# Recurrence preparation: four-step decay products built in place in F, a separate output buffer, a smaller T, and staggered early steps for the second active head

A Trainium2 kernel in Tile, reviewed for correctness before it was run.

## The reference

~~~python
import jax, jax.numpy as jnp
from jax import lax
import numpy as np
D_MODEL = 1024
BATCH = 1
SEQ = 1024
DEPTH = 2
N_MIXERS = 2
N_A_LAYERS = (DEPTH + 1) // 2
N_B_LAYERS = DEPTH // 2
HGRN_EXPAND = 128
HGRN_HEADS = D_MODEL // HGRN_EXPAND
HGRN_HEAD_K = HGRN_EXPAND
HGRN_HEAD_V = D_MODEL // HGRN_HEADS
HGRN_CHUNK = 32
CONV_WIDTH = 31
D_FF = 4 * D_MODEL
DEEPNORM_ALPHA = (2.0 * DEPTH) ** 0.25
DEEPNORM_BETA = (8.0 * DEPTH) ** -0.25
LN_EPS = 1e-5
RMS_EPS = 1e-6
GATE_EPS = 1e-6
kernel_name = "hgrn2_conformer_interleaved_deepnorm"
def layer_norm(x, g, b):
    x32 = x.astype(jnp.float32)
    mu = jnp.mean(x32, axis=-1, keepdims=True)
    var = jnp.mean(jnp.square(x32 - mu), axis=-1, keepdims=True)
    y = (x32 - mu) * lax.rsqrt(var + LN_EPS) * g.astype(jnp.float32) + b.astype(jnp.float32)
    return y.astype(x.dtype)
def chunkwise_gated_recurrence(q, k, v, b):
    C = q.shape[-2]
    causal = jnp.tril(jnp.ones((C, C), dtype=bool))[:, :, None]
    def step(S, inp):
        qc, kc, vc, bc = inp
        diff = bc[..., :, None, :] - bc[..., None, :, :]
        decay = jnp.where(causal, jnp.exp(jnp.where(causal, diff, 0.0)), 0.0)
        scores = jnp.einsum('bhtd,bhsd,bhtsd->bhts', qc, kc, decay)
        o = (jnp.einsum('bhts,bhsv->bhtv', scores, vc)
             + jnp.einsum('bhtd,bhdv->bhtv', qc * jnp.exp(bc), S))
        b_last = bc[..., -1:, :]
        S = (jnp.exp(b_last)[..., 0, :, None] * S
             + jnp.einsum('bhsd,bhsv->bhdv', kc * jnp.exp(b_last - bc), vc))
        return S, o
    S0 = jnp.zeros(q.shape[1:3] + (q.shape[-1], v.shape[-1]), jnp.float32)
    _, o = lax.scan(step, S0, (q, k, v, b))
    return o
def hgrn2_mixer(h, w_in, lb, norm_g, w_out):
    B_, S_, D = h.shape
    H, dk, dv, C = HGRN_HEADS, HGRN_HEAD_K, HGRN_HEAD_V, HGRN_CHUNK
    nC = S_ // C
    proj = h @ w_in
    q, fz, v, g = jnp.split(proj, 4, axis=-1)
    q = jax.nn.silu(q.astype(jnp.float32))
    lb32 = lb.astype(jnp.float32)
    f = lb32 + (1.0 - lb32) * jax.nn.sigmoid(fz.astype(jnp.float32))
    log_f = jnp.log(jnp.maximum(f, GATE_EPS))
    k = 1.0 - f
    def to_chunks(t, d):
        return t.astype(jnp.float32).reshape(B_, nC, C, H, d).transpose(1, 0, 3, 2, 4)
    qc, kc, vc = to_chunks(q, dk), to_chunks(k, dk), to_chunks(v, dv)
    bc = jnp.cumsum(to_chunks(log_f, dk), axis=-2)
    o = chunkwise_gated_recurrence(qc, kc, vc, bc)
    o = o.transpose(1, 0, 3, 2, 4).reshape(B_, S_, H, dv)
    o = o * lax.rsqrt(jnp.mean(jnp.square(o), axis=-1, keepdims=True) + RMS_EPS)
    o = o * norm_g.astype(jnp.float32).reshape(H, dv)
    o = o.reshape(B_, S_, D) * jax.nn.silu(g.astype(jnp.float32))
    return o.astype(h.dtype) @ w_out
def conformer_conv_mixer(h, w_pw1, b_pw1, w_dw, b_dw, ln_g, ln_b, w_pw2, b_pw2):
    u = h @ w_pw1 + b_pw1
    a, gate = jnp.split(u, 2, axis=-1)
    u = a * jax.nn.sigmoid(gate)
    u = lax.conv_general_dilated(
        u, w_dw[:, None, :].astype(u.dtype), window_strides=(1,), padding=[(CONV_WIDTH - 1, 0)],
        dimension_numbers=('NWC', 'WIO', 'NWC'), feature_group_count=D_MODEL) + b_dw
    u = jax.nn.silu(layer_norm(u, ln_g, ln_b))
    return u @ w_pw2 + b_pw2
def setup_inputs(seed: int = 0) -> dict:
    key = jax.random.key(seed)
    ks = jax.random.split(key, 20)
    D, F, K = D_MODEL, D_FF, CONV_WIDTH
    beta = DEEPNORM_BETA
    def nrm(k, shape, scale):
        return jax.random.normal(k, shape, jnp.float32) * scale
    x = nrm(ks[0], (BATCH, SEQ, D), 1.0)
    ln_mix_g = 1.0 + nrm(ks[1], (DEPTH, D), 0.02)
    ln_mix_b = nrm(ks[2], (DEPTH, D), 0.02)
    ln_ffn_g = 1.0 + nrm(ks[3], (DEPTH, D), 0.02)
    ln_ffn_b = nrm(ks[4], (DEPTH, D), 0.02)
    ffn_w1 = nrm(ks[5], (DEPTH, D, F), D ** -0.5 * beta)
    ffn_w2 = nrm(ks[6], (DEPTH, F, D), F ** -0.5 * beta)
    col_scale = jnp.concatenate([jnp.ones((2 * D,), jnp.float32), jnp.full((D,), beta, jnp.float32),
                                 jnp.ones((D,), jnp.float32)])
    a_w_in = nrm(ks[7], (N_A_LAYERS, D, 4 * D), D ** -0.5) * col_scale
    a_lb_logits = nrm(ks[8], (N_A_LAYERS, D), 0.5)
    a_norm_g = 1.0 + nrm(ks[9], (N_A_LAYERS, D), 0.02)
    a_w_out = nrm(ks[10], (N_A_LAYERS, D, D), D ** -0.5 * beta)
    b_w_pw1 = nrm(ks[11], (N_B_LAYERS, D, 2 * D), D ** -0.5)
    b_b_pw1 = nrm(ks[12], (N_B_LAYERS, 2 * D), 0.02)
    b_w_dw = nrm(ks[13], (N_B_LAYERS, K, D), K ** -0.5)
    b_b_dw = nrm(ks[14], (N_B_LAYERS, D), 0.02)
    b_ln_g = 1.0 + nrm(ks[15], (N_B_LAYERS, D), 0.02)
    b_ln_b = nrm(ks[16], (N_B_LAYERS, D), 0.02)
    b_w_pw2 = nrm(ks[17], (N_B_LAYERS, D, D), D ** -0.5 * beta)
    b_b_pw2 = nrm(ks[18], (N_B_LAYERS, D), 0.02)
    return {"x": x, "ln_mix_g": ln_mix_g, "ln_mix_b": ln_mix_b, "ln_ffn_g": ln_ffn_g, "ln_ffn_b": ln_ffn_b,
            "ffn_w1": ffn_w1, "ffn_w2": ffn_w2,
            "a_w_in": a_w_in, "a_lb_logits": a_lb_logits, "a_norm_g": a_norm_g, "a_w_out": a_w_out,
            "b_w_pw1": b_w_pw1, "b_b_pw1": b_b_pw1, "b_w_dw": b_w_dw, "b_b_dw": b_b_dw,
            "b_ln_g": b_ln_g, "b_ln_b": b_ln_b, "b_w_pw2": b_w_pw2, "b_b_pw2": b_b_pw2}
def reference(x, ln_mix_g, ln_mix_b, ln_ffn_g, ln_ffn_b, ffn_w1, ffn_w2,
              a_w_in, a_lb_logits, a_norm_g, a_w_out,
              b_w_pw1, b_b_pw1, b_w_dw, b_b_dw, b_ln_g, b_ln_b, b_w_pw2, b_b_pw2):
    lb_soft = jax.nn.softmax(a_lb_logits.astype(jnp.float32), axis=0)
    lb_all = jnp.cumsum(lb_soft, axis=0) - lb_soft[0]
    for i in range(DEPTH):
        j = i // N_MIXERS
        if i % N_MIXERS == 0:
            mix = hgrn2_mixer(x, a_w_in[j], lb_all[j], a_norm_g[j], a_w_out[j])
        else:
            mix = conformer_conv_mixer(x, b_w_pw1[j], b_b_pw1[j], b_w_dw[j], b_b_dw[j],
                                       b_ln_g[j], b_ln_b[j], b_w_pw2[j], b_b_pw2[j])
        x = layer_norm(DEEPNORM_ALPHA * x + mix, ln_mix_g[i], ln_mix_b[i])
        ff = jnp.square(jax.nn.relu(x @ ffn_w1[i])) @ ffn_w2[i]
        x = layer_norm(DEEPNORM_ALPHA * x + ff, ln_ffn_g[i], ln_ffn_b[i])
    return x
_drawn_inputs = setup_inputs
def setup_inputs(seed=0):
    import zlib
    import numpy as np
    out = dict(_drawn_inputs(seed))
    spreads = {}
    factors = {'a_norm_g': 8.0,
     'b_b_pw1': 8.0,
     'b_b_dw': 7.133,
     'b_ln_g': 8.0,
     'b_ln_b': 8.0,
     'b_b_pw2': 4.16}
    for name, (base, spread) in spreads.items():
        noise = np.random.default_rng([zlib.crc32(name.encode()), seed]).standard_normal(out[name].shape)
        drawn = base * np.exp(spread * noise) if base else spread * noise
        out[name] = __import__('jax').numpy.asarray(drawn.astype(out[name].dtype))
    for name, factor in factors.items():
        out[name] = (out[name] * factor).astype(out[name].dtype)
    return out
~~~

## The kernel before

This version passed the check below.

Parts that the change does not touch are left out, as marked.

~~~python
from contextlib import ExitStack
from math import prod
import concourse.bass as bass
import concourse.tile as tile
from concourse import mybir
from concourse.masks import make_identity
F32 = mybir.dt.float32
F32R = mybir.dt.float32r
I32 = mybir.dt.int32
AF = mybir.ActivationFunctionType
ALU = mybir.AluOpType
PSUM = bass.MemoryType.PSUM
P = 128
D = 1024
S = 1024
KB = D // P
H = 8
HT = 512
NTB = HT // P
TAPS = 31
PAD = TAPS - 1
NFC = 8
ALPHA = 4.0 ** 0.25
LN_EPS = 1e-5
RMS_EPS = 1e-6
GATE_EPS = 1e-6
QSCALE = 2.0**-30
NRM, LB, BPW1, BDW, CLG, CLB, TAP = 0, 8, 16, 32, 40, 48, 56
NPAR = TAP + KB * TAPS
KBYTES = 220
PAIRS = [("q", 0), ("q", 1), ("q", 2), ("q", 3), ("g", 0), ("q", 4), ("q", 5), ("q", 6), ("g", 1), ("q", 7), ("g", 2), ("g", 3)]
NPOOL = 12
SEQ = "P00 P01 P02 P03 P04 P05 P06 P07 P10 P11 P12 P13 N0 P14 F0 P15 S0 P16 P17 UA0 UA1 UA2 UA3 UA4 N1 UA5 F1 UA6 S1 UA7 UB0 UB1 UB2 UB3 UB4 UB5 UB6 UB7"
ORDER = (1, 2, 6, 5, 7, 3, 4)
# ... lines 35 to 40 left out
class Slots:
# ... lines 42 to 50 left out
    def load(self, pieces=1):
# ... lines 52 to 59 left out
        if self.behind:
            self.nc.gpsimd.tensor_copy(out=raw[:, :1], in_=self.behind.pop())
        step = 1024 // pieces
        for i in range(pieces):
            c = slice(i * step, (i + 1) * step)
            self.nc.sync.dma_start(out=raw[:, c], in_=src[:, c])
            self.split(slot, raw, c)
            yield
        self.count(slot)
    def count(self, slot):
        if self.spare:
            self.made += 1
            if self.made in self.when and self.made * self.rate // 8 > (self.made - 1) * self.rate // 8:
                self.spare(slot[:, 1, :1].bitcast(F32))
    def ahead(self, n):
        while self.todo and len(self.queue) < n:
            for _ in self.load():
                pass
# ... lines 78 to 81 left out
class Forms(Slots):
# ... lines 83 to 90 left out
    def add(self, x, y, out=None):
        out = self.sums() if out is None else out
        self.vector.tensor_tensor(out=out, in0=x, in1=y, op=ALU.add)
        return out
# ... lines 95 to 115 left out
    def ahead(self, n):
        while self.todo and len(self.queue) < n:
            units = self.todo[0]
            if isinstance(units[0], tuple):
                units = self.todo[0] = [self.unit(*u) for u in units]
            if all([next(u, units) is None for u in units]):
                continue
            self.todo.pop(0)
# ... lines 124 to 132 left out
WAIT = object()
class Background:
# ... lines 135 to 137 left out
    def pump(self):
        now = self.pe[0] - self.margin
        while True:
            busy = False
            for jobs, clock in ((self.pooled, self.pool), (self.jobs, self.dve)):
                if jobs and clock[0] < now and not (self.hold and clock is self.pool):
                    busy |= self.step(jobs)
            if not busy:
                break
        for clock in (self.pool, self.dve):
            clock[0] = max(clock[0], now)
    @staticmethod
    def step(jobs):
        at = next(jobs[0], jobs)
        if at is jobs:
            jobs.pop(0)
        return at is not WAIT
    def flush(self, job):
        for jobs in (self.pooled, self.jobs):
            while job in jobs:
                self.step(jobs)
    def chore(self):
        if self.chores:
# ... lines 161 to 172 left out
def body(ctx, tc, d, out):
    nc = tc.nc
    cst = ctx.enter_context(tc.tile_pool(name="cst", bufs=1))
    stat = ctx.enter_context(tc.tile_pool(name="stat", bufs=4))
    dram = ctx.enter_context(tc.tile_pool(name="dram", bufs=1, space=bass.MemoryType.DRAM))
    space = ctx.enter_context(tc.tile_pool(name="space", bufs=1)).ring(KBYTES * 1024)
    banks = ctx.enter_context(tc.tile_pool(name="ps", bufs=1, space=PSUM)).tile([P, 8, HT], F32, name="ps")
    edge = [0]
    def view(kb, shape, dt=F32, name="t"):
        at, top = int(kb * 1024), KBYTES * 1024
        if at < edge[0]:
            if edge[0] < top:
                space.tile([P, (top - edge[0]) // 4], F32, name="gap")
            edge[0] = 0
        if at > edge[0]:
            space.tile([P, (at - edge[0]) // 4], F32, name="gap")
        edge[0] = at + (prod(shape) + 7) // 8 * 32
        return space.tile([P, *shape], dt, name=name)
# ... lines 191 to 200 left out
    class Room:
        def __init__(self, parts, want):
            self.rings = {}
            parts = [list(p) for p in parts]
            for name, (shape, n, *dt) in sorted(want.items(), key=lambda w: -prod(w[1][0])):
                kb, at = (prod(shape) + 7) // 8 / 32, []
                for _ in range(n):
                    part = next(p for p in parts if p[1] - p[0] >= kb)
                    at.append(part[0])
                    part[0] += kb
# ... lines 211 to 222 left out
    def product(ps, parts, start=True):
        n = len(parts)
        for i, ((lh, ll), (rh, rl)) in enumerate(parts):
            tensor.matmul(ps, lh, rh, start=start and i == 0, stop=False, skip_group_check=not start)
            tensor.matmul(ps, lh, rl, start=False, stop=False, skip_group_check=not start)
            tensor.matmul(ps, ll, rh, start=False, stop=i == n - 1, skip_group_check=not start)
        bg.chore()
        bg.pump()
# ... lines 231 to 248 left out
    par = cst.tile([P, NPAR], F32, name="par")
    ident = cst.tile([P, P], F32, name="ident")
    wide_t, rows = (HT,), (NTB, P)
    XF, VS, VO = {}, {}, {}
    x00, x10, x01, x11, t6 = [view(kb, (4, HT), F32, "xr") for kb in run(112, 5, 8)]
    a0, a1, a2, a3, s5 = [view(kb, (2, 1024), F32, "vr") for kb in run(152, 5, 8)]
    vd = [[dram.tile([P, NTB, HT], F32, name=f"vd{m}{n}") for n in range(2)] for m in range(2)]
# ... lines 256 to 261 left out
    def tick(n=1):
        for _ in range(n):
            ticks[0] += 1
            for at, job in [w for w in waiting if w[0] <= ticks[0]]:
                waiting.remove((at, job))
                job()
    sums = {}
    def block_sums(name, layer, c, after=None, gap=0):
        t = sums[name, layer, c] = dram.tile([4, P, 1024], F32, name=f"sum_{name}{layer}{c}")
        v, w = t.rearrange("a p n -> p a n"), d[name][layer, c].rearrange("a p n -> p a n")
        queue = nc.sync if after is not None else nc.gpsimd
        if after is not None:
            nc.sync.dma_start(out=t[0:4:2, 0, 0:1], in_=after)
        queue.dma_start(out=v[:, 0:2], in_=w[:, 0:4:2])
# ... lines 276 to 293 left out
    def outs_v(i):
        VO[i] = [view({1: 64, 6: 144, 5: 112, 4: 136}[i] + 2 * t, wide_t, F32, "vo") for t in range(NTB)]
    def cut_x(i, raw, ks=range(4)):
        if i not in XF:
            form_x(i)
        for k in ks:
# ... lines 300 to 312 left out
    def v_out(i, t):
# ... lines 314 to 318 left out
        if i == 4:
            nc.scalar.activation(o, ps, AF.Copy, scale=-1.0)
        elif i == 7:
            vector.scalar_tensor_tensor(out=o, in0=o, scalar=-1.0, in1=ps, op0=ALU.mult, op1=ALU.subtract)
# ... lines 323 to 352 left out
    nhalf = cst.tile([P, 8], F32, name="nhalf")
    nc.gpsimd.memset(nhalf, -0.5)
    qs = cst.tile([P, 1], F32, name="qs")
# ... lines 356 to 387 left out
    sm = cst.tile([P, 4, H], F32, name="sm")
    lb, oml, nrm = cst.tile([P, H], F32, name="lb"), cst.tile([P, H], F32, name="oml"), cst.tile([P, H], F32, name="nrm")
# ... lines 390 to 403 left out
    od = [[dram.tile([P, HT], F32, name=f"od{h}{n}") for n in range(2)] for h in range(H)]
    zd = [dram.tile([P, H, HT], F32, name=f"zd{n}") for n in range(2)]
    fs = ring((152, 156, 128, 132), (2, HT), "fs", F32R)
    free = [view(kb, wide_t, F32, "pr") for kb in run(112, 5, 2)]
    total = view(122, wide_t, F32, "total")
    made, blocks_of, at_block, at_form = [], {}, [0], [0]
    def load_block():
        p, b = divmod(at_block[0], 4)
        if p < len(PAIRS) and free:
            at_block[0] += 1
            raw = blocks_of[p, b] = free.pop(0)
            nc.sync.dma_start(out=raw, in_=d["wp"][p, b])
    def make_form(wait=1):
# ... lines 417 to 423 left out
        def plus(out, x, y):
            vector.tensor_tensor(out=out, in0=x, in1=y, op=ALU.add)
        raw = total if i == 6 else b[{1: 0, 2: 1, 5: 2, 7: 0, 3: 1, 4: 3}[i]]
        if i == 6:
            plus(total, b[0], b[3])
            plus(b[1], b[1], total)
        elif i == 5:
            plus(b[2], b[2], b[3])
        def low():
            vector.tensor_tensor(out=lo, in0=raw, in1=hi.bitcast(F32), op=ALU.subtract)
            if i == 2:
                plus(b[0], b[0], b[2])
            if i in (5, 7, 3, 4):
                free.append(raw)
                load_block()
        def high():
            nc.scalar.copy(out=hi, in_=raw)
            later(wait, low)
        later(wait if i in (6, 5) else 0, high)
    level_ps, out_ps = (banks[:, k : k + 2].rearrange("p k (a b) -> p (k a) b", b=P) for k in (3, 5))
    state_ps = banks[:, 7].rearrange("p (a b) -> p a b", b=P)
    qk, gates, vts = {}, {}, {}
    def mul(o, a, b):
        vector.tensor_tensor(out=o, in0=a, in1=b, op=ALU.mult)
    def cutout(t, at, dims):
        return bass.AP(tensor=t.tensor, offset=t.offset + at, ap=[t.ap[0], *dims])
    def load_values(i, at=None):
        h, half = divmod(i, 2)
        vts[i] = vs() if at is None else at
        nc.sync.dma_start(out=vts[i], in_=vd[h // 4][half][:, :, h % 4 * P : (h % 4 + 1) * P])
    def recurrence(h):
        B = qk[h]
        Q, K = B[:, 0], B[:, 1]
        n2 = 2 * HT
        F, T = p1("f"), p1("T")
        totals = {1: F}
        at = 0
        for n in (2, 4, 8, 16, 32, 64, 128):
            totals[n] = T[:, at : at + n2 // n]
            at += n2 // n
        def total(n):
            t = totals[n].rearrange("p (b s) -> p s b", s=2)
            mul(totals[2 * n], t[:, 0], t[:, 1])
        def scale(n):
            nb = n2 // (2 * n)
            o = cutout(Q, n, [[n2 - n, 2], [2 * n, nb], [1, n]])
            mul(o, o, cutout(totals[n], 0, [[1, 2], [2, nb], [0, n]]))
        def levels(i, a, b):
            for s in range(0, n2, 32):
                c, r = divmod(s, P)
                tensor.matmul(level_ps[r : r + 32, c, 32 * i : 32 * i + 32], a[:, s : s + 32], b[:, s : s + 32], start=True, stop=True)
        def put(i):
            near = mask[:, i : i + 1, :].to_broadcast([P, 2 * NTB, 32]).bitcast(I32)
            vector.copy_predicated(blocks, near, level_ps[:, :, 32 * i : 32 * i + 32])
        def lay(r):
            nc.scalar.copy(out=A[r : r + 32, :, r : r + 32], in_=blocks[r : r + 32])
        def far(r):
            nc.scalar.copy(out=A[r : r + 32, :, r + 32 :], in_=level_ps[r : r + 32, :, r + 32 :])
        vector.tensor_scalar(out=F, in0=K, scalar1=GATE_EPS, scalar2=None, op0=ALU.max)
        mul(Q, Q, F)
        total(1)
        later(1, lambda: nc.scalar.activation(K, K, AF.Identity, bias=qs, scale=-QSCALE))
        yield
        scale(1)
        yield
        total(2)
        scale(2)
        yield
        rt, kd = p1("rt"), p1("kd")
        other, mine = [[n2 - 4, 2], [8, P], [1, 4]], [[n2 + 4, 2], [8, P], [1, 4]]
        total(4)
        vector.reciprocal(rt, totals[4])
        nc.scalar.copy(out=cutout(kd, 4, other), in_=cutout(B, 4, other))
        yield
        mul(cutout(kd, 0, mine), cutout(B, 0, mine), cutout(rt, 0, [[1, 2], [2, P], [0, 4]]))
        scale(4)
        yield
        total(8)
        yield
        levels(1, K, Q)
        total(16)
        later(1, lambda: (scale(8), put(1)))
        yield
        levels(0, kd[:, 1], kd[:, 0])
        total(32)
        later(1, lambda: put(0))
        yield
        if h == H - 1:
            load_values(2 * h, F[:, :HT].rearrange("p (a b) -> p a b", a=NTB))
        levels(2, K, Q)
        total(64)
        later(1, lambda: (scale(16), put(2)))
        yield
        for n in (32, 64):
            for s in range(0, n2, 2 * n):
                c, r = divmod(s, P)
                tensor.matmul(level_ps[r : r + n, c, r + n : r + 2 * n], K[:, s : s + n], Q[:, s + n : s + 2 * n], start=True, stop=True)
            if n == 32:
                later(1, lambda: scale(32))
                later(2, lambda: [lay(r) for r in range(0, P, 32)])
                yield
        dec = p1("dec")
        later(1, lambda: (scale(64), vector.tensor_copy(out=dec, in_=totals[P])))
        later(2, lambda: [far(r) for r in range(0, P - 32, 32)])
        yield
        yield
        nk = 2 * NTB - 1
        for c in range(nk):
            tensor.transpose(out_ps[:, c, :], K[:, c * P : (c + 1) * P], ident)
        kt = p1("kt")
        later(1, lambda: nc.scalar.copy(out=kt[:, :nk], in_=out_ps[:, :nk]))
        if h == H - 1:
            load_values(2 * h + 1, F[:, HT:].rearrange("p (a b) -> p a b", a=NTB))
        yield
        o, on = F.rearrange("p (a b) -> p a b", b=P), kt.rearrange("p a b -> p (a b)")
        ready, states = set(), [None]
        def settle(half):
            ss = stat.tile([P, 2, 4], F32, tag="ss", name="ss")
            cs = range(half * NTB, half * NTB + NTB)
            for c in cs:
                nc.scalar.activation(o[:, c], out_ps[:, c, :], AF.Square, scale=1.0 / QSCALE, accum_out=ss[:, 0, c % NTB : c % NTB + 1])
            nc.gpsimd.tensor_scalar(out=ss[:, 1], in0=ss[:, 0], scalar1=1.0 / P, scalar2=RMS_EPS, op0=ALU.mult, op1=ALU.add)
            power_m_half(ss[:, 0], ss[:, 1], 4)
            def rest():
                for c in cs:
                    nc.scalar.activation(o[:, c], out_ps[:, c, :], AF.Copy, scale=ss[:, 0, c % NTB : c % NTB + 1])
                ready.add(half)
            later(3, rest)
        def give(half):
            while half not in ready:
                tick()
            part, cs = slice(half * HT, (half + 1) * HT), slice(half * NTB, half * NTB + NTB)
            for c in range(half * NTB, half * NTB + NTB):
                tensor.transpose(out_ps[:, c, :], o[:, c], ident)
            def end():
                nc.scalar.activation(on[:, part], out_ps[:, cs].rearrange("p a b -> p (a b)"), AF.Copy, scale=nrm[:, h : h + 1])
                if h == H - 1:
                    lastly[half] = on[:, part]
                    done[h, half] = ticks[0]
                else:
                    later(2, store)
            def store():
                nc.sync.dma_start(out=od[h][half], in_=on[:, part])
                done[h, half] = ticks[0]
            later(1, end)
        def values(c):
            return vts[2 * h + c // NTB][:, c % NTB]
        def outer(cs):
            for c in cs:
                tensor.matmul(state_ps[:, c % NTB], kt[:, c, :], values(c), start=True, stop=True)
        def chain(cs):
            for c in cs:
                new = p1("state")
                if c == 0:
                    vector.tensor_copy(out=new, in_=state_ps[:, 0])
# ... lines 579 to 602 left out
    lastly, done, stored = {}, {}, {}
    recs, active, pace, alone = [], [], [0.0, 0.0], [False]
    LAG = 9
    def take():
        at = owners["at"] % 4
        owners["at"] += 1
        assert owners.get(at) not in gates, owners[at]
        owners[at] = None
        return p1("t"), at
    owners = {"at": 0}
    def silu(out, t, then):
        sg = p1("sq")
        nc.scalar.activation(sg, t, AF.Sigmoid)
        later(2, lambda: (mul(out, t, sg), then()))
    def evacuate(p, i, st, ps):
        kind, j = PAIRS[p]
# ... lines 619 to 624 left out
        if i in (1, 6, 5):
            st[i] = take()
            nc.scalar.copy(out=st[i][0], in_=ps)
            return
        if kind == "q" and j not in qk:
            qk[j] = p1("qk")
        part = slice(n * HT, (n + 1) * HT)
        def gated_key(src, scale):
            K = qk[j][:, 1, part]
            nc.scalar.activation(K, src, AF.Sigmoid, scale=scale)
            nc.scalar.activation(K, K, AF.Identity, bias=lb[:, j : j + 1], scale=oml[:, j : j + 1])
        if i == 4:
            if kind == "q":
                gated_key(ps, -1.0)
                return
            t, at = take()
            sg = p1("sq")
            nc.scalar.activation(sg, ps, AF.Sigmoid, scale=-1.0)
            later(2, lambda: (vector.scalar_tensor_tensor(out=t, in0=ps, scalar=-1.0, in1=sg, op0=ALU.mult, op1=ALU.mult), gate(t, at)()))
            return
        t, at = st[{2: 1, 7: 5, 3: 6}[i]]
        if i == 7:
            vector.scalar_tensor_tensor(out=t, in0=t, scalar=-1.0, in1=ps, op0=ALU.mult, op1=ALU.subtract)
        else:
            vector.tensor_tensor(out=t, in0=t, in1=ps, op=ALU.add)
        if kind == "g":
            later(1, lambda: silu(t, t, gate(t, at)))
        elif m == 0:
            later(1, lambda: silu(qk[j][:, 0, part], t, lambda: None))
        else:
            later(1, lambda: gated_key(t, 1.0))
    turn_of = {"z": 0, "a": 1, "b": 2}
    def pair_product(p, i, f, st):
        ps = banks[:, st["banks"]["a" if i == 2 else "b" if i in (5, 3) else "z"]]
        for k in range(4):
            (lh, ll), (rh, rl) = two(f, slice(k * P, (k + 1) * P)), two(XF[i], k)
            group = {"skip_group_check": i not in (1, 2, 5)}
            tensor.matmul(ps, lh, rh, start=i in (1, 2, 5) and k == 0, stop=False, **group)
            tensor.matmul(ps, lh, rl, start=False, stop=False, **group)
            tensor.matmul(ps, ll, rh, start=False, stop=k == 3, **group)
            if k == 3:
                later(1 if p == len(PAIRS) - 1 and i in (3, 4) else 3, lambda: evacuate(p, i, st, ps))
            slot()
    def step():
        if recs and (not active or len(active) == 1 and active[0][2] >= LAG):
            active.append([recs[0], recurrence(recs.pop(0)), 0])
        if not active:
            return False
        if not (len(active) == 1 and active[0][0] == H - 1 and active[0][2] >= LAG):
            alone[0] = not alone[0]
            if alone[0]:
                return True
        for one in list(active):
            one[2] += 1
            print('STEP',one[0],one[2],ticks[0])
            if next(one[1], one) is one:
                active.remove(one)
        return True
    def slot():
        tick()
        gate_turn()
        pace[0] += pace[1]
        if pace[0] >= 1:
            pace[0] = pace[0] - 1 if step() else 0.0
    to_load, loaded, to_gate = [], [], []
    def gate_turn():
        now = ticks[0]
        if to_load and len(loaded) < 2 and done.get(to_load[0], now) <= now - 7:
            at = to_load.pop(0)
            u = p1("u")
            nc.sync.dma_start(out=u, in_=od[at[0]][at[1]])
            loaded.append((at, u, now))
        if loaded and loaded[0][0] in gates and loaded[0][2] <= now - 9:
            (h, half), u, _ = loaded.pop(0)
            g = gates.pop((h, half))
            mul(g, u, g)
            def store():
                nc.sync.dma_start(out=zd[half][:, h, :], in_=g)
                stored[h, half] = ticks[0]
            later(2, store)
    oT, ws = [None, None], [[None] * 4, [None] * 4]
    def part_in(hi, lo, src):
        nc.scalar.copy(out=hi, in_=src)
        later(2, lambda: vector.tensor_tensor(out=lo, in0=src, in1=hi.bitcast(F32), op=ALU.subtract))
    staged = {}
    def fetch(n, kb):
        for i in range(4):
            staged[n, i] = view(kb + 4 * i, (1024,), F32, "raw")
            nc.sync.dma_start(out=staged[n, i], in_=d["wout"][n, i])
    def split_w(n, i, kb):
# ... lines 715 to 723 left out
        o = oT[half][0]
        part_in(o[:, 0, h : h + 2], o[:, 1, h : h + 2], staged[half][h // 2])
    sixth = {}
    def bring(half):
        assert not loaded and not to_load and done[H - 2, half] <= ticks[0] - 4
        sixth[half] = p1("u")
        nc.sync.dma_start(out=sixth[half], in_=od[H - 2][half])
    def last_in(h, half, u):
        g = gates.pop((h, half))
        mul(u, u, g)
        later(1, lambda: part_in(oT[half][0][:, 0, h], oT[half][0][:, 1, h], u))
    def seam():
        plan = [
            (5, lambda: fetch(0, 0)), (15, lambda: split_w(0, 0, 136)), (17, lambda: split_w(0, 1, 144)), (19, lambda: split_w(0, 3, 120)),
            (21, lambda: split_w(0, 2, 152)), (13, lambda: heads_in(0, 0, 4, 32)), (19, lambda: heads_in(0, 4, 6, 32)),
            (24, lambda: split_heads(0, 0)), (26, lambda: split_heads(0, 2)), (29, lambda: split_heads(0, 4)),
            (16, lambda: bring(0)), (17, lambda: bring(1)), (27, lambda: last_in(H - 2, 0, sixth[0])), (36, lambda: last_in(H - 1, 0, lastly[0])),
            (21, lambda: heads_in(1, 0, 6, 64)), (38, lambda: split_heads(1, 0)), (41, lambda: split_heads(1, 2)), (44, lambda: split_heads(1, 4)),
            (25, lambda: fetch(1, 80)), (39, lambda: split_w(1, 0, 112)), (42, lambda: split_w(1, 1, 128)),
            (45, lambda: split_w(1, 2, 96)), (47, lambda: split_w(1, 3, 104)),
            (43, lambda: last_in(H - 2, 1, sixth[1])), (46, lambda: last_in(H - 1, 1, lastly[1])),
        ]
        for n, job in plan:
            later(n, job)
    for _ in range(5):
        load_block()
    v_products(3, [lambda: cut_v(4, a3), make_form, make_form])
    v_products(4, [make_form])
    fs.views.append(view(160, (2, HT), F32R, "fs"))
    two_t, chunks = (2 * HT,), (2 * NTB, P)
    p1 = Room(
        ((144, 152), (164, 172), (136, 144), (172, KBYTES)),
        {
            "qk": ((2, 2 * HT), 3), "kd": ((2, 2 * HT), 1), "at": (chunks, 1), "f": (two_t, 1), "T": (two_t, 1), "kt": (chunks, 1), "t": (wide_t, 4),
            "sq": (wide_t, 2), "u": (wide_t, 2), "mask": ((3, 32), 1), "blocks": ((2 * NTB, 32), 1), "rt": ((2 * P,), 1), "state": ((P,), 8), "dec": ((2 * NTB,), 2),
        },
    )
    vs = ring((124, 126), rows, "v")
    mask = p1("mask")
    A, blocks = p1("at"), p1("blocks")
    nc.sync.dma_start(out=mask, in_=d["mask"])
    nc.gpsimd.memset(A, 0.0)
    nc.gpsimd.memset(blocks, 0.0)
    for i in range(2):
        load_values(i)
    make_form()
    tick(4)
    for p, (kind, j) in enumerate(PAIRS):
        st = {"banks": dict(turn_of)}
        turn_of = {"z": turn_of["a"], "a": turn_of["b"], "b": turn_of["z"]}
        print('PAIR',p,ticks[0])
        pace[1] = 0.0 if p == 0 else 0.6 if p < 3 else 0.5
        if kind == "g" and p < len(PAIRS) - 1:
            to_load += [(2 * j, 0), (2 * j + 1, 1), (2 * j, 1), (2 * j + 1, 0)]
        if p == len(PAIRS) - 1:
            seam()
        for i in ORDER:
            if kind == "q" and i == 2:
                while any(a[0] <= j - 3 for a in active) or recs and recs[0] <= j - 3:
                    tick()
                    step()
            pair_product(p, i, made.pop(0), st)
            later(2, make_form)
            if (7 * p + ORDER.index(i)) % 6 == 1 and len(to_sum) > 4:
                block_sums(*to_sum.pop(0), gap=12)
        if kind == "q":
            later(4, lambda j=j: recs.append(j))
    early_out = ((0, 0), (1, 0), (2, 0))
    for k in range(KB):
        for (t, n), ps in zip(early_out, (banks[:, i] for i in range(3))):
# ... lines 794 to 797 left out
            slot()
    while step():
        tick()
    tick(100)
    assert not waiting and not loaded and not to_load and not gates, (waiting, gates)
    order.close()
    oT = [o[0] for o in oT]
    def split(hi, lo, ps, scale=None):
        if scale is None:
            nc.scalar.copy(out=hi, in_=ps)
            vector.tensor_tensor(out=lo, in0=ps, in1=hi.bitcast(F32), op=ALU.subtract)
        else:
            nc.scalar.activation(hi, ps, AF.Copy, scale=scale)
            vector.scalar_tensor_tensor(out=lo, in0=ps, scalar=scale, in1=hi.bitcast(F32), op0=ALU.mult, op1=ALU.subtract)
    def vec(kb, name, layer):
        t = view(kb, (D,), F32, name)
# ... lines 814 to 819 left out
    def rstd_of(bs):
        mv = stat.tile([P, 5], F32, tag="mv", name="mv")
# ... lines 822 to 825 left out
    def moments(yt):
        bs = stat.tile([P, 2, 6], F32, tag="bs", name="bs")
# ... lines 828 to 831 left out
    def act_norm(yt, g, b, junk, behind=None):
        if behind is not None:
            nc.gpsimd.tensor_copy(out=junk[:, :1], in_=behind)
        m = stat.tile([P, 5], F32, tag="mv", name="mv")
# ... lines 836 to 854 left out
    kept = [dram.tile([NTB, P, D], F32, name=f"kept{h}") for h in range(2)]
    hf = [[{i: dram.tile([P, 1024], F32, name=f"hf{l}_{c}_{i}") for i in ORDER} for c in range(NFC)] for l in range(2)]
    ha = [dram.tile([P, 2048], F32, name=f"ha{c}") for c in range(NFC)]
# ... lines 858 to 874 left out
    for half in range(2):
        for t in range(NTB):
            nc.sync.dma_start(out=y[half][:, t], in_=d["x"][half * HT + t * P : half * HT + (t + 1) * P])
    ts, t4s = ring(run(200, 2, 2), wide_t, "t"), ring(run(212, 4, 2), wide_t, "t4")
    early = [Slots(nc, vector, slots((204,), "fw"), raws((0,))), Slots(nc, vector, slots((112, 120), "fw"), raws((96, 100)))]
    early.append(Slots(nc, vector, slots((144,), "fw"), raws((152,))))
# ... lines 881 to 886 left out
    def x1_form(t, i, src=None, k=0):
        turn(tt[t][i] if src is None else src, xf[i], t, k, 4)
    def x1_block(half, t):
        norm(y[half][:, t, :], g, b)
# ... lines 891 to 897 left out
    for half in range(2):
        for t, n in early_out + ((0, 1), (1, 1), (3, 0), (2, 1), (3, 1)) if half == 0 else [(t, n) for t in range(NTB) for n in range(2)]:
            ps = acc()
            if half or (t, n) not in early_out:
                product(ps, wide(oT[half], t, ws[n]))
            yv = y[half][:, t, n * HT : (n + 1) * HT]
            vector.scalar_tensor_tensor(out=yv, in0=yv, scalar=ALPHA, in1=ps, op0=ALU.mult, op1=ALU.add)
            if n == 1:
                if half == 1 and t == 0:
                    early[0].ahead(1)
                x1_block(half, t)
                if half == 0 and t:
                    bg.chore()
    for e in early[1:]:
        e.ahead(2)
    def store(layer, c, i, q, src):
        dst = hf[layer][c][i].rearrange("p (q h n) -> p q h n", q=2, h=2)
        nc.sync.dma_start(out=dst if q is None else dst[:, q], in_=src)
    class Up:
        def __init__(self):
            self.zs, self.ws = bank((0, 1, 2, 5)), bank((6, 7))
            self.c = ring(run(56, 4, 2), wide_t, "c")
            self.hr = ring(run(168, 2, 8), (2, 2, HT), "hr")
            self.t = ring(run(184, 4, 2), (2, 256), "ht")
            self.of = {}
        def put(self, hr, m, n, t, src, scale):
            nc.scalar.activation(t, src, AF.Relu, scale=scale)
            nc.scalar.activation(hr[:, m, n], t, AF.Square)
        def settle(self, c):
# ... lines 927 to 931 left out
        def form(self, c, i, f, copies=None, late=False):
            u = self.of.setdefault(c, {})
            for q in range(2):
# ... lines 935 to 946 left out
                else:
                    t = u[{2: 1, 7: 5, 3: 6}[i], q]
                    vector.tensor_tensor(out=t, in0=t, in1=ps, op=ALU.add)
                    if i == 2:
                        if not late:
                            self.first(u, q)
                        continue
                    m, n, scale = {7: (1, 1, -1.0), 3: (0, 1, 1.0)}[i]
                    self.put(u["h", q], m, n, t, t, scale)
            if i == 4:
                for q in range(2):
# ... lines 958 to 988 left out
    def down_all(y, fw, fh, after, then=None, first=None):
        z, w = [banks[:, gi] for gi in range(4)], [banks[:, 4 + gi] for gi in range(4)]
        place = {1: (0, 0, ALU.add), 2: (0, 0, ALU.add), 6: (0, 1, ALU.add), 5: (1, 1, ALU.subtract), 7: (1, 1, ALU.subtract)}
        place.update({3: (0, 1, ALU.add), 4: (1, 0, ALU.subtract)})
        def one(gi, i, f, h, start=False):
            half, tb = divmod(gi, 2)
            def tok(q):
# ... lines 996 to 1006 left out
        for i in ORDER:
            for c in range(NFC if i != 4 else 2):
                f, h = fw.take(), fh.take()
                if c == 2 and i == 1 and first:
                    first(f[0][:, 1, :1].bitcast(F32))
                fw.ahead(4)
                fh.ahead(4)
                for gi in range(4):
                    one(gi, i, f, h, c == 0 and i in (1, 2, 5))
                    if c == NFC - 1:
                        into(gi, i)
# ... lines 1018 to 1023 left out
        for gi in range(4):
            for c in range(0, NFC - 2, 2):
                one(gi, 4, f[c : c + 2], h[c : c + 2])
            into(gi, 4)
            if gi == 0:
                rings["aux"] = bank((0, 4))
            if gi == 1 and then:
                then()
            end = after(gi // 2, gi % 2)
# ... lines 1033 to 1038 left out
    def spare(after):
        if not hold:
            return
        slot, raw = hold
        now = stat.tile([P, 2, 4], F32, tag="ss", name="ss")[:, 0, :1]
        nc.vector.tensor_copy(out=now, in_=after)
        if staged:
# ... lines 1046 to 1048 left out
            ready[key] = tuple(dram.tile([P, 1024], F32, name=f"ready{len(ready)}_{i}") for i in range(2))
            for i in range(2):
                nc.sync.dma_start(out=ready[key][i], in_=slot[:, i])
        if ahead:
# ... lines 1053 to 1055 left out
            staged.append((name, at))
    t7s = ring((48, 50), wide_t, "t7")
    fw = Forms(nc, vector, slots((144, 152, 48, 112, 120), "fw"), raws(run(192, 4, 4)), raws(run(160, 2, 4), "sum"), spare, 3, range(44))
    fw.todo = [[(blocks("w1q", 0, c), 2 if c < 2 else 0)] for c in range(NFC)]
# ... lines 1060 to 1069 left out
    up.form(0, 2, early[1].take(1)[0], late=True)
    up.form(1, 1, early[1].take(1)[0], ring((208, 210), wide_t, "c1"))
    fw.ahead(1)
    up.form(1, 2, early[2].take(1)[0], late=True)
# ... lines 1074 to 1076 left out
    for c in range(NFC):
# ... lines 1078 to 1085 left out
        if c == 0:
            up.settle(1)
            hold += [view(208, (2, 1024), F32, "spare"), view(216, (1024,), F32, "next")]
    y = [view(32 + 16 * h, (NTB, D), F32, "y") for h in range(2)]
    fw = Slots(nc, vector, slots([112, 120, 144, 152, 128, 136, 168], "dw"), raws([192, 196, 200, 204, 160, 164], "dr"), spare, 5, range(12, 56))
# ... lines 1091 to 1099 left out
    def to_conv(half, t):
        def normed():
            if half == 0 and t % 2:
                norm(y[half][:, t, :], g, b)
            else:
# ... lines 1105 to 1123 left out
    down_all(y, fw, fh, to_conv, plan_conv, residual)
    assert not ahead and not staged
    rings["mm"] = bank((1, 5, 2, 6))
    stA = {"hr": ring(run(0, 2, 8), (8, 256), "ha"), "r": ring(run(16, 2, 2), wide_t, "r")}
    big = Room(((144, 176), (216, 220)), {"u": ((PAD + HT,), 6), "r": (wide_t, 2), "cb": (wide_t, 4), "prod": (wide_t, 3), "z": (wide_t, 2), "halo": ((KB, PAD), 1)})
    cvs = bank((3, 7))
    halo = big("halo")
# ... lines 1131 to 1158 left out
    def convolve_pool(j, u, sums):
# ... lines 1160 to 1162 left out
        sums["cb"] = cb = big("cb")
        if gate[0] is not None:
            nc.gpsimd.tensor_copy(out=cb[:, :1], in_=gate[0])
            gate[0] = None
        for k in range(TAPS - NPOOL, TAPS):
            first = k == TAPS - NPOOL
            tp = cb if first else big("prod")
            nc.scalar.activation(tp, u[:, k : k + HT], AF.Copy, scale=tap(j, k))
            if not first:
                pool.tensor_tensor(out=cb, in0=cb, in1=tp, op=ALU.add)
                yield
    def convolve(half, j, u, sums, other):
# ... lines 1175 to 1177 left out
        if gate[1]:
            nc.vector.tensor_copy(out=ca[:, :1], in_=gate[1].pop())
        nc.scalar.activation(ca, u[:, :HT], AF.Identity, bias=par[:, BDW + j : BDW + j + 1], scale=tap(j, 0))
        for i in range(1, TAPS - NPOOL):
            if i == 6:
# ... lines 1183 to 1190 left out
        def back():
# ... lines 1192 to 1196 left out
            if j % 4 == 3:
                if j == 3:
                    cs[half] = stat.tile([P, NTB, 2, 6], F32, tag="cs", name="cs", bufs=1)
# ... lines 1200 to 1202 left out
    def normalise(half):
# ... lines 1204 to 1207 left out
        mv = stat.tile([P, NTB, 5], F32, tag="mv4", name="mv", bufs=2)
# ... lines 1209 to 1218 left out
        for n in range(2):
            for t in range(NTB):
                cv = ct[half][:, t, n * HT : (n + 1) * HT]
                if n == 0 and t % 2:
                    vector.tensor_scalar(out=cv, in0=cv, scalar1=mv[:, t, 3:4], scalar2=mv[:, t, 4:5], op0=ALU.mult, op1=ALU.add)
                else:
                    nc.scalar.activation(cv, cv, AF.Identity, bias=mv[:, t, 4:5], scale=mv[:, t, 3:4])
    def finish(half):
        st = sT[half]
        def one(j):
            pt = rings["aux"]()
            for t in range(NTB):
# ... lines 1231 to 1353 left out
def kernel(**inputs):
# ... lines 1355 to 1358 left out
    for name, a in _layout(inputs).items():
        arrays[f"in_{name}_dram"] = a
        aps[name] = nc.dram_tensor(f"in_{name}_dram", a.shape, mybir.dt.from_np(a.dtype), kind="ExternalInput").ap()
    out = nc.dram_tensor("out_0_dram", (S, D), F32, kind="ExternalOutput").ap()
# ... lines 1363 to 1367 left out
~~~

## The change

The change replaces the first two doubling levels of the gated recurrence with direct cumulative products inside blocks of four, held in `F`. Q then takes one full multiply, and the block-of-four totals are read from every fourth element of `F`. Because `F` now lives longer, the per-head output gets its own buffer `o`, paid for mostly by shrinking `T`. The first six steps of the younger active head are issued one tick late, so that its vector work interleaves with the older head's.

~~~diff
--- before.py
+++ after.py
@@ -455,20 +455,21 @@
         B = qk[h]
         Q, K = B[:, 0], B[:, 1]
         n2 = 2 * HT
         F, T = p1("f"), p1("T")
-        totals = {1: F}
+        fours = F.rearrange("p (b s) -> p b s", s=4)
+        totals = {4: fours[:, :, 3]}
         at = 0
-        for n in (2, 4, 8, 16, 32, 64, 128):
+        for n in (8, 16, 32, 64, 128):
             totals[n] = T[:, at : at + n2 // n]
             at += n2 // n
         def total(n):
             t = totals[n].rearrange("p (b s) -> p s b", s=2)
             mul(totals[2 * n], t[:, 0], t[:, 1])
         def scale(n):
             nb = n2 // (2 * n)
-            o = cutout(Q, n, [[n2 - n, 2], [2 * n, nb], [1, n]])
-            mul(o, o, cutout(totals[n], 0, [[1, 2], [2, nb], [0, n]]))
+            o, step = cutout(Q, n, [[n2 - n, 2], [2 * n, nb], [1, n]]), 4 if n == 4 else 1
+            mul(o, o, cutout(totals[n], 0, [[step, 2], [2 * step, nb], [0, n]]))
         def levels(i, a, b):
             for s in range(0, n2, 32):
                 c, r = divmod(s, P)
                 tensor.matmul(level_ps[r : r + 32, c, 32 * i : 32 * i + 32], a[:, s : s + 32], b[:, s : s + 32], start=True, stop=True)
@@ -479,26 +480,27 @@
             nc.scalar.copy(out=A[r : r + 32, :, r : r + 32], in_=blocks[r : r + 32])
         def far(r):
             nc.scalar.copy(out=A[r : r + 32, :, r + 32 :], in_=level_ps[r : r + 32, :, r + 32 :])
         vector.tensor_scalar(out=F, in0=K, scalar1=GATE_EPS, scalar2=None, op0=ALU.max)
+        later(1, lambda: nc.scalar.activation(K, K, AF.Identity, bias=qs, scale=-QSCALE))
+        yield
+        pairs, kpairs, kfours = F.rearrange("p (b s) -> p b s", s=2), K.rearrange("p (b s) -> p b s", s=2), K.rearrange("p (b s) -> p b s", s=4)
+        mul(kpairs[:, :, 0], kpairs[:, :, 0], pairs[:, :, 1])
+        mul(pairs[:, :, 1], pairs[:, :, 1], pairs[:, :, 0])
+        yield
+        mul(kfours[:, :, :2], kfours[:, :, :2], fours[:, :, 3:].to_broadcast([P, 2 * P, 2]))
+        mul(fours[:, :, 2:], fours[:, :, 2:], fours[:, :, 1:2].to_broadcast([P, 2 * P, 2]))
         mul(Q, Q, F)
-        total(1)
-        later(1, lambda: nc.scalar.activation(K, K, AF.Identity, bias=qs, scale=-QSCALE))
-        yield
-        scale(1)
-        yield
-        total(2)
-        scale(2)
         yield
         rt, kd = p1("rt"), p1("kd")
         other, mine = [[n2 - 4, 2], [8, P], [1, 4]], [[n2 + 4, 2], [8, P], [1, 4]]
-        total(4)
         vector.reciprocal(rt, totals[4])
         nc.scalar.copy(out=cutout(kd, 4, other), in_=cutout(B, 4, other))
         yield
         mul(cutout(kd, 0, mine), cutout(B, 0, mine), cutout(rt, 0, [[1, 2], [2, P], [0, 4]]))
         scale(4)
         yield
+        total(4)
         total(8)
         yield
         levels(1, K, Q)
         total(16)
@@ -534,9 +536,9 @@
         later(1, lambda: nc.scalar.copy(out=kt[:, :nk], in_=out_ps[:, :nk]))
         if h == H - 1:
             load_values(2 * h + 1, F[:, HT:].rearrange("p (a b) -> p a b", a=NTB))
         yield
-        o, on = F.rearrange("p (a b) -> p a b", b=P), kt.rearrange("p a b -> p (a b)")
+        o, on = p1("o"), kt.rearrange("p a b -> p (a b)")
         ready, states = set(), [None]
         def settle(half):
             ss = stat.tile([P, 2, 4], F32, tag="ss", name="ss")
             cs = range(half * NTB, half * NTB + NTB)
@@ -676,10 +678,12 @@
                 return True
         for one in list(active):
             one[2] += 1
             print('STEP',one[0],one[2],ticks[0])
-            if next(one[1], one) is one:
-                active.remove(one)
+            def go(one=one):
+                if next(one[1], one) is one:
+                    active.remove(one)
+            later(1 if one is not active[0] and one[2] <= 6 else 0, go)
         return True
     def slot():
         tick()
         gate_turn()
@@ -753,9 +757,9 @@
     two_t, chunks = (2 * HT,), (2 * NTB, P)
     p1 = Room(
         ((144, 152), (164, 172), (136, 144), (172, KBYTES)),
         {
-            "qk": ((2, 2 * HT), 3), "kd": ((2, 2 * HT), 1), "at": (chunks, 1), "f": (two_t, 1), "T": (two_t, 1), "kt": (chunks, 1), "t": (wide_t, 4),
+            "qk": ((2, 2 * HT), 3), "kd": ((2, 2 * HT), 1), "at": (chunks, 1), "f": (two_t, 1), "o": (chunks, 1), "T": ((2 * P,), 1), "kt": (chunks, 1), "t": (wide_t, 4),
             "sq": (wide_t, 2), "u": (wide_t, 2), "mask": ((3, 32), 1), "blocks": ((2 * NTB, 32), 1), "rt": ((2 * P,), 1), "state": ((P,), 8), "dec": ((2 * NTB,), 2),
         },
     )
     vs = ring((124, 126), rows, "v")
~~~

## The check

The check is the build for the chip, then a run in the instruction-level simulator with its race detector on. The run must end, and the outputs must be finite and agree with the reference within bounds. The ways it can end:

A. it passes
B. a data race: two accesses to the same memory (SBUF, PSUM or DRAM) that nothing orders, a PSUM bank conflict among them
C. a semaphore race: a wait that different increments can meet, or an increment or clear that is not ordered with a wait and can change what the wait sees
D. deadlock or hang: instructions wait on each other for ever, whether the build finds the cycle, the simulator stops, or the run times out
E. NaN or inf turns up in an output or on the way
F. wrong values: finite, but they differ from the reference by more than the check allows
G. a read of memory that was never written or still holds another tile's data, or an access out of bounds
H. the build refuses the kernel: no space, an operand or instruction that the hardware rules do not allow, or a check of the builder such as low-precision accumulation
I. the chip stops the program with an error

## The review, before the run

**Arithmetic in a block of four.**
- Step 2 gives K0·f1 and K2·f3, and F becomes [f0, f0f1, f2, f2f3].
- Step 3 first multiplies K0 and K1 by `fours[:, :, 3:]`, which is still f2f3 at that point. It then multiplies F2 and F3 by f0f1, so F is the inclusive prefix product.
- `mul(Q, Q, F)` follows. Old `scale(1)` and `scale(2)` gave Q the inclusive prefix and K the exclusive suffix, and the new code gives the same up to rounding. The smallest product is 1e-24, as before.

**Indices.**
- `totals[4] = fours[:, :, 3]` has 256 elements with step 4 and offset 3.
- In `scale(4)` the cutout uses steps 4 and 8. Its last element is 3 + 4 + 8·127 = 1023, inside `F`.
- `total(4)` splits the strided view into steps 4 and 8 and fills 128 entries of `T`.
- `T` now needs 128+64+32+16+8 = 248 of its 256 elements.
- The broadcasts are [P, 256, 1] to [P, 256, 2], matching their partners. In-place operands are either identical or disjoint.

**Space.** The three `qk` buffers fill the three 8 KB parts. The last part holds:
- kd 8 KB
- at, f, o and kt 16 KB
- t 8 KB, sq 4 KB and u 4 KB
- T, blocks and rt 3 KB
- state 4 KB
- mask 0.375 KB and dec 0.0625 KB

That is 47.4375 KB of 48 KB, ending at 219.4375. It fits with first-fit order.

**Reuse across two heads.** Head h+1 starts only once h has done `LAG` = 9 steps, and the yield count is unchanged.
- `F`: last read in step 6 (`total(4)`) and rewritten by the next head alongside step 10. The last head loads values into it from step 9, after that read.
- `T`: last read one tick after step 11 (`scale(64)` and the copy to `dec`). The next head first writes it in its own step 6, beside step 15 at the earliest.
- Sharing `F` would have been wrong, and the separate buffer removes that. The next head's `o` comes after its `kt` rewrite, and the older head reads `kt` (as `on`) after `o`, so the old limit covers it.
- `kd` and `rt`: same steps as before.
- Tile orders these accesses from emission order, so no new unordered pair appears.

**Deferred steps, the least trusted place.** `later(1 if one is not active[0] and one[2] <= 6 else 0, go)` must not let a step overtake the previous one or the K conversion.
- `alone` makes effective steps at least two ticks apart while any head is this young. Step 1 goes at t+1 and converts K during tick t+2. Step 2 is issued no earlier than after that tick, even if the older head finishes and the delay falls to zero.
- `go` binds `one` by default, and the loop runs over a copy of `active`.
- Only `give` calls `tick()` from inside a step, and it lies far past step 6. A deferred `go` therefore never nests a tick inside a tick.
- This assumes that the hidden `later` runs a zero delay at once. `make_form` already uses `later(... else 0, high)` in a way that makes sense only then.

**Seam timing.** Steps after the sixth and the older head's steps keep their ticks. The `done` values, the asserts in `bring`, and the releases of 136, 144 and 120–128 do not move.

**PSUM and hardware rules.** Steps 1 to 6 touch no PSUM. All operands start at partition 0, so the Trainium skill's page on VectorE gives no quadrant hazard. Every new vector operand has at most three free dimensions, as before.

**Uninitialised reads.** `o[:, c]` is written whole by the Square activation before any transpose. `rt` and every used part of `T` are written before they are read.

Chances: A 0.89, B 0.01, C 0.01, D 0.02, E 0.01, F 0.03, G 0.01, H 0.02, I 0.00.

Forecast: A

## The result

The version passed the check.

## An earlier try

An earlier version of this change produced NaN or inf:

~~~text
NonfiniteError: ps_70 has 109 nonfinite elements, 0.4435221354166667%
~~~

From that version to this one:

~~~diff
--- before.py
+++ after.py
@@ -531,19 +531,19 @@
         yield
         nk = 2 * NTB - 1
         for c in range(nk):
             tensor.transpose(out_ps[:, c, :], K[:, c * P : (c + 1) * P], ident)
         kt = p1("kt")
         later(1, lambda: nc.scalar.copy(out=kt[:, :nk], in_=out_ps[:, :nk]))
         if h == H - 1:
             load_values(2 * h + 1, F[:, HT:].rearrange("p (a b) -> p a b", a=NTB))
         yield
-        o, on = F.rearrange("p (a b) -> p a b", b=P), kt.rearrange("p a b -> p (a b)")
+        o, on = p1("o"), kt.rearrange("p a b -> p (a b)")
         ready, states = set(), [None]
         def settle(half):
             ss = stat.tile([P, 2, 4], F32, tag="ss", name="ss")
             cs = range(half * NTB, half * NTB + NTB)
             for c in cs:
                 nc.scalar.activation(o[:, c], out_ps[:, c, :], AF.Square, scale=1.0 / QSCALE, accum_out=ss[:, 0, c % NTB : c % NTB + 1])
             nc.gpsimd.tensor_scalar(out=ss[:, 1], in0=ss[:, 0], scalar1=1.0 / P, scalar2=RMS_EPS, op0=ALU.mult, op1=ALU.add)
             power_m_half(ss[:, 0], ss[:, 1], 4)
             def rest():
@@ -752,19 +752,19 @@
     for _ in range(5):
         load_block()
     v_products(3, [lambda: cut_v(4, a3), make_form, make_form])
     v_products(4, [make_form])
     fs.views.append(view(160, (2, HT), F32R, "fs"))
     two_t, chunks = (2 * HT,), (2 * NTB, P)
     p1 = Room(
         ((144, 152), (164, 172), (136, 144), (172, KBYTES)),
         {
-            "qk": ((2, 2 * HT), 3), "kd": ((2, 2 * HT), 1), "at": (chunks, 1), "f": (two_t, 1), "T": (two_t, 1), "kt": (chunks, 1), "t": (wide_t, 4),
+            "qk": ((2, 2 * HT), 3), "kd": ((2, 2 * HT), 1), "at": (chunks, 1), "f": (two_t, 1), "o": (chunks, 1), "T": ((2 * P,), 1), "kt": (chunks, 1), "t": (wide_t, 4),
             "sq": (wide_t, 2), "u": (wide_t, 2), "mask": ((3, 32), 1), "blocks": ((2 * NTB, 32), 1), "rt": ((2 * P,), 1), "state": ((P,), 8), "dec": ((2 * NTB,), 2),
         },
     )
     vs = ring((124, 126), rows, "v")
     mask = p1("mask")
     A, blocks = p1("at"), p1("blocks")
     nc.sync.dma_start(out=mask, in_=d["mask"])
     nc.gpsimd.memset(A, 0.0)
     nc.gpsimd.memset(blocks, 0.0)
~~~

## Which parts matter

Each of these was run through the same check:

- the change without its part at lines 469 to 470 (from `o = cutout(Q, n, [[n2 - n, 2], [2 * n, nb], [1, n]])`) of the kernel before: gave wrong values ("output 0 (1, 1024, 1024): relative error 6.477e-02 (under 2e-2 is asked for); farthest at (0, 504, 355): 0.40511053800582886 for -0.07020556926727295")

## Why

**Two buffers instead of one for `F` and the output.** In the kernel before, the gates in `F` were last read by `scale(1)` in step 2. Now `totals = {4: fours[:, :, 3]}` keeps `F` live until `total(4)` in step 6.

- While an older head is active, a new one starts no earlier than when the older one has done `LAG` = 9 steps, so at the smallest lag its step k runs beside the older head's step k + 9.
- The older head names its output in step 14, beside the younger head's step 5. `scale(4)` and `total(4)` still need `F` in steps 5 and 6.
- `"f"` has one buffer. With `o` an alias of `F`, the older head's output writes can land in the factors of the younger one. Tile would order such accesses in emission order, and the reader would then get another head's numbers.

The earlier try had this alias and ended with `ps_70 has 109 nonfinite elements`. The version that passed differs from it only in `o = p1("o")`, the added `"o"` entry and the smaller `T`. Products of up to 32 such values can overflow, which fits the message. The calls of `settle` are in the lines left out, so the exact read that took the foreign data is not shown.

**Space for that buffer.** The three `qk` buffers fill the three 8 KB parts. The 48 KB part held 46.4375 KB, and a 4 KB `o` would have made 50.4375 KB. `T` now holds only 128 + 64 + 32 + 16 + 8 = 248 values, so `(2 * P,)` is enough and the sum is 47.4375 KB. Had `T` stayed at `two_t`, `next(p for p in parts if p[1] - p[0] >= kb)` would have found no part (not run).

**The stride of the totals.** `cutout` takes only the tensor, the offset and the partition entry from its argument, and its free dims are given by hand. It therefore keeps offset 3 of `totals[4]` but loses the step of 4. The line `[[step, 2], [2 * step, nb], [0, n]]` puts it back and reads elements 3, 7, …, 1023.

Without that part, `scale(4)` reads 3, 4, …, 258: finite prefix products from the wrong places, most of them not block totals. That run gave finite wrong values, `relative error 6.477e-02`. `total(4)` and `vector.reciprocal(rt, totals[4])` use the strided view itself, and `rt` is compact, so steps 1 and 2 remain right there.

**Order inside a block of four.** Each K multiply comes before the F multiply that changes its factor. `kpairs` is multiplied by f1 and f3 before `pairs[:, :, 1]` is overwritten. `kfours[:, :, :2]` is multiplied by f2f3 before `fours[:, :, 2:]` becomes the full prefix. Swapping either pair would fold extra gates into K and give finite wrong values (not run).

**Deferred steps.** `later(1 if one is not active[0] and one[2] <= 6 else 0, go)` delays a step by at most one tick, and `alone` keeps effective steps of young heads at least two ticks apart. Step 1 then converts K by tick t + 2, and step 2 comes no earlier than after that tick. `go(one=one)` fixes the head; at most two heads are active and a deferred one is the last in the loop, so for it a plain closure over `one` would name the same head (not run). No run isolates this part.

**T between heads.** In the lines shown, the older head reads `T` for the last time one tick after step 11. The younger one first writes it in step 6, beside step 15 at the earliest.

## On a chip

The new steps are a chain of dependent in-place VectorE instructions, and the Trainium skill's VectorE page says that queue order alone does not make such a read after a write safe, so on a chip they rest on the waits that Tile emits; the simulator and its race detector found no fault there. Whether the new products and the staggered steps save time was not measured in anything shown.

## The review in hindsight

The forecast was right. The step that decided it was the buffer count, though step 14 only names `o` and its first write comes one tick after step 15: "`o`: written from step 14, when the next head is in step 5 and still needs `F`. Sharing `F` would have been wrong, and the separate buffer removes that." The earlier try is that shared form, and it ended in nonfinite values.

The index check of `scale(4)`, "Its last element is 3 + 4 + 8·127 = 1023", covered the other place that the runs show to be decisive. The run without that part gave wrong values.

The review named the deferred steps as the least trusted place. No run tests them alone, so the evidence neither supports nor refutes that ranking. Its reading of a zero delay in `later` was marked as an assumption and remains one, since that helper is in the lines left out.

## What to carry to other kernels

When a change makes a buffer live longer, count its new last read against every other user of the same bytes, including an alias taken much later by the previous trip of a software pipeline. Put the steps of both trips side by side with each lag that the schedule allows. When a packed array becomes a strided view of another tile, look for every helper that rebuilds the access pattern by hand: it may keep the offset and drop the step, and the result can be finite and wrong.
